# A change to a kernel

A Trainium2 kernel in raw Bass. Each change is traced through the code before it is run; then its result is given, and at the end why.

## The inputs

From the reference program:

~~~python
D_MODEL = 1024
BATCH = 1
SEQ = 1024
DEPTH = 1
GRID_W = 64
CTX_LEN = 256
D_MIX = D_MODEL
D_ATTN = D_MIX // 2
D_POOL = D_MIX - D_ATTN
MLA_HEADS = 4
QK_NOPE_DIM = 128
QK_ROPE_DIM = 64
QK_HEAD_DIM = QK_NOPE_DIM + QK_ROPE_DIM
V_HEAD_DIM = D_ATTN // MLA_HEADS
Q_LORA_RANK = 256
KV_LORA_RANK = 128
ROPE_AXIS_DIM = QK_ROPE_DIM // 2
ROPE_BASE = 10000.0
POOL_WINDOWS = (2, 4, 8, 16)
POOL_GROUPS = len(POOL_WINDOWS)
POOL_GROUP_DIM = D_POOL // POOL_GROUPS
Q_BLOCK = 128
NORM_EPS = 1e-6
OFF_CQ = 0
OFF_CKV = OFF_CQ + Q_LORA_RANK
OFF_KR = OFF_CKV + KV_LORA_RANK
OFF_GA = OFF_KR + QK_ROPE_DIM
OFF_PIN = OFF_GA + D_ATTN
OFF_GP = OFF_PIN + D_POOL
D_IN_PROJ = OFF_GP + D_POOL
DEPTH_2 = 2
N_EVEN = (DEPTH_2 + 1) // 2
N_ODD = DEPTH_2 // 2
CHUNK = 64
EPS = 1e-6
RET_HEADS = 4
RET_DV = D_MODEL // 2 // RET_HEADS
RET_DK = RET_DV
GLA_HEADS = 4
GLA_DV = D_MODEL // 2 // GLA_HEADS
GLA_DK = GLA_DV // 2
GLA_RANK = 16
GLA_TAU = 16.0
AB_IN = sum(AB_SIZES)
HGRN_DK = 128
def setup_inputs(seed=0):
    out = dict(first_inputs(seed))
    for name, value in second_inputs(seed + 1).items():
        if name != "x":
            out[name + "_2"] = value
    return out
def setup_inputs(seed=0):
    import zlib
    import numpy as np
    out = dict(_drawn_inputs(seed))
    spreads = {}
    factors = {'ctx': 6.634,
     'c_ctx': 3.5,
     'b_mod': 3.04,
     'q_lora_g': 8.0,
     'kv_lora_g': 6.098,
     'q_norm_g': 8.0,
     'k_norm_g': 8.0,
     'pool_scale': 2.733,
     'norm_mix_g_2': 2.807,
     'norm_ffn_g_2': 7.829,
     'final_norm_g_2': 8.098,
     'gla_b_a2_2': 3.723,
     'ret_norm_g_2': 21.721,
     'gla_norm_g_2': 8.0,
     'hgrn_lb_logits_2': 7.348,
     'hgrn_norm_g_2': 24.822}
    for name, (base, spread) in spreads.items():
        noise = np.random.default_rng([zlib.crc32(name.encode()), seed]).standard_normal(out[name].shape)
        drawn = base * np.exp(spread * noise) if base else spread * noise
        out[name] = __import__('jax').numpy.asarray(drawn.astype(out[name].dtype))
    for name, factor in factors.items():
        out[name] = (out[name] * factor).astype(out[name].dtype)
    return out
~~~

## The kernel

This version passes the check below. Parts that the changes do not touch are left out, as marked.

~~~python
import math
from contextlib import ExitStack, contextmanager
import numpy as np
import concourse.bass as bass
from concourse import mybir
P = 128
F32 = mybir.dt.float32
I32 = mybir.dt.int32
U32 = mybir.dt.uint32
ALU = mybir.AluOpType
ACT = mybir.ActivationFunctionType
AX = mybir.AxisListType
ds = bass.ds
D = 1024
T = 1024
CTX = 256
NT = T // P
# ... lines 18 to 21 left out
QK = NOPE + ROPE
LORA_Q, LORA_KV = 256, 128
LR = LORA_Q + LORA_KV + ROPE
KEYS = T + CTX
NK = KEYS // P
# ... lines 27 to 34 left out
WIDTHS = (256, 264, 272, 288)
# ... lines 36 to 41 left out
PAD = 16
# ... lines 43 to 70 left out
def stage(nc, name, *sems):
    handles = [nc.alloc_semaphore(f"{name}_{s}") for s in sems]
    with nc.Block() as block:
        yield (block, *handles)
    nc.clear_and_free_semaphores(handles)
    nc.all_engine_barrier()
# ... lines 77 to 79 left out
    def at(self, off, *shape):
        n = math.prod(shape)
        ap = self.t[:, off:off + n]
        if len(shape) == 2:
            return ap.rearrange("p (a b) -> p a b", a=shape[0])
        if len(shape) == 3:
            return ap.rearrange("p (a b c) -> p a b c", a=shape[0], b=shape[1])
        return ap
# ... lines 88 to 95 left out
def norm_stage(nc, g, name, src, n, eps_d, dst, scale, shift=None, rows_out=None):
    ss, sq, rs = g.small.at(0, 16), g.small.at(16, 16), g.small.at(32, 16)
    junk, xs = g.scratch.at(0, D), g.scratch.at(D, 2, D)
    with stage(nc, name, "squares", "root", "rstd", "xs", "tr", "ev", "sh", "r0", "r1") as (block, squares, root, rstd, xs_ready, tr_done, ev_done, shifted, r0, r1):
# ... lines 100 to 112 left out
        def _(act):
            with act.Fori(0, n) as t:
                nc.scalar.activation(junk, src[:, ds(t, 1), :].rearrange("p a d -> p (a d)"), ACT.Square, accum_out=ss[:, ds(t, 1)]).then_inc(squares, 1)
                act.drain()
            nc.scalar.activation(sq[:, 0:n], ss[:, 0:n], ACT.Sqrt, scale=1.0 / D, bias=g.eps[:, 0:1]).then_inc(root, 1)
        @block.vector
        def _(dve):
            dve.wait_ge(root, 1)
            nc.vector.reciprocal(rs[:, 0:n], sq[:, 0:n]).then_inc(rstd, 1)
            with dve.Fori(0, n // 2) as i:
                for b in range(2):
                    dve.wait_ge(tr_done, i * 2 + (b + 3))
                    nc.vector.tensor_tensor(dst[:, :, ds((i * 2 + b) * P, P)],
                                            g.ps[:, 2 * b:2 * b + 2, :].rearrange("p a (k t) -> p (a k) t", t=P),
                                            scale.unsqueeze(2).broadcast_to([P, KD, P]), ALU.mult).then_inc(ev_done, 1)
# ... lines 128 to 132 left out
        def _(pool):
            credit(pool, tr_done, 2)
            pool.wait_ge(rstd, 1)
            with pool.Fori(0, n // 2) as i:
                for b in range(2):
                    pool.wait_ge(tr_done, i * 2 + (b + 1))
# ... lines 139 to 143 left out
        def _(pe):
            credit(pe, ev_done, 2)
            with pe.Fori(0, n // 2) as i:
                for b in range(2):
                    pe.wait_ge(xs_ready, i * 2 + (b + 1))
                    pe.wait_ge(ev_done, i * 2 + (b + 1))
                    for k in range(KD):
                        last = nc.tensor.transpose(g.ps[:, 2 * b + k // 4, (k % 4) * P:(k % 4 + 1) * P], xs[:, b, k * P:(k + 1) * P], g.ident)
                    last.then_inc(tr_done, 1)
# ... lines 153 to 210 left out
def start_loads(nc, g, *loads):
    with nc.Block() as block:
        @block.sync
        def _(sp):
            for b, to, of in loads:
                sp.dma_start(to, of).then_inc(g.early[b], 16)
# ... lines 217 to 223 left out
        return nc.vector.tensor_copy(out, in_)
    return nc.scalar.activation(out, in_, ACT.Copy)
# ... lines 226 to 231 stand in the diff
    w = I["w_in"].rearrange("a k n -> (a k) n")
    o_ga, o_pin, o_gp = LR, LR + 512, LR + 1024
# ... lines 234 to 241 left out
    lr = A.at(35392, NK, LR)
# ... lines 243 to 249 left out
    W = T + PAD
    pt, s2, s4, inv = A.at(12288, 4, W), A.at(43584, W), A.at(44624, W), A.at(45664, T)
    wp, pscale = A.at(47424, 4, P), A.at(47936, 512)
    ss, sq, rs = g.small.at(0, NK), g.small.at(10, NK), g.small.at(20, NK)
    lss, lsq, lrs = g.small.at(30, NK, 2), g.small.at(50, NK, 2), g.small.at(70, NK, 2)
    hss, hsq, hrs = ([g.small.at(o + b, 2, HEADS) for b in (0, 90)] for o in (0, 8, 16))
    vectors = [I["b_mod"].rearrange("a d -> (a d)"), I["norm_g"].rearrange("a d -> (a d)"),
               I["q_lora_g"].rearrange("a d -> (a d)"), I["kv_lora_g"].rearrange("a d -> (a d)"),
               I["norm_mix_g_2"].rearrange("a d -> (a d)"), I["norm_ffn_g_2"].rearrange("a d -> (a d)"),
# ... lines 259 to 264 stand in the diff
    def norm_of(t):
        return ht_x[:, :, t * P:(t + 1) * P] if t < NT else ht_c[:, :, (t - NT) * P:(t - NT + 1) * P]
    def fills(i):
        before = [min(FILL, n + n // 2) for n in (i, i + 1)]
        return range(before[0], before[1] if i < NK else FILL)
# ... lines 270 to 280 stand in the diff
            def load_x(t):
                src = I["x"].rearrange("a t d -> (a t) d")[t * P:(t + 1) * P, :] if t < NT else I["ctx"].rearrange("a t d -> (a t) d")[(t - NT) * P:(t - NT + 1) * P, :]
                sp.dma_start(tile_of(t), src).then_inc(x_in[t], 16)
# ... lines 284 to 291 left out
            sp.dma_start(w_lr, blocks_of(w, 0, LR)(0)).then_inc(w_l, 16)
            for t in range(2, NK):
# ... lines 294 to 300 left out
            sp.wait_ge(xs_made, 6)
# ... lines 302 to 305 left out
            sp.wait_ge(x_tr, NK)
            sp.dma_start(w0, blocks_of(w, o_ga, 512)(0)).then_inc(w_ga, 16)
            sp.wait_ge(lr_made, NK)
            sp.dma_start(w1, blocks_of(w, o_gp, 512)(0)).then_inc(w_gp, 16)
            for j in range(FILL):
                t, half = j % NT, j // NT
                sp.wait_ge(fill_taken, j + 1)
                sp.dma_start(g.br_dram[t * P:(t + 1) * P, half * 512:(half + 1) * 512], staged[j % 2]).then_inc(br_out[j % 2], 16)
                if j == NT:
                    sp.wait_ge(fill, NT)
                    sp.dma_start(w0, blocks_of(w, o_pin, 512)(0)).then_inc(w_pin, 16)
            for i in range(2):
                sp.wait_ge(br_out[i], 16 * (FILL // 2))
            sp.wait_ge(h_tr, NK)
            sp.dma_start(wp, I["w_pool"].rearrange("a g c n -> c (a g) n")).then_inc(w_p, 16)
            sp.dma_start(pscale, rows(I["pool_scale"].rearrange("a n -> (a n)"))).then_inc(w_p, 16)
            sp.wait_ge(rope_taken, NK)
            for half in (1, 0):
                sp.dma_start(g.br[:, :, half * 512:(half + 1) * 512], g.br_dram.rearrange("(t p) d -> p t d", p=P)[:, :, half * 512:(half + 1) * 512]).then_inc(br_in, 16)
            for n, f in enumerate(F_ORDER):
                if n:
                    sp.wait_ge(pooled, n)
# ... lines 328 to 330 left out
        def _(pe):
            def turn_x(t):
                b = 2 + 2 * (t % 2)
                pe.wait_ge(xs_made, t + 1)
# ... lines 335 to 346 left out
            def turn_latents(t):
                pe.wait_ge(lat_made, t + 1)
                if t:
                    pe.wait_ge(lat_taken, t)
# ... lines 351 to 353 left out
            def products(t):
                pe.wait_ge(lat_taken, t + 1)
                if t:
                    pe.wait_ge(qk_taken, t)
                if t >= 2:
                    pe.wait_ge(nope_taken, t - 1)
                    pe.wait_ge(rope_taken, t - 1)
# ... lines 361 to 367 left out
            def turn_heads(t):
                pe.wait_ge(vals_made, t + 1)
                pe.wait_ge(qk_taken, min(t + 2, NK))
                vals, rop = vals_of[t % 2], rop_of[t % 2]
                if t + 1 == NK:
                    pe.wait_ge(nope_taken, t)
                    pe.wait_ge(rope_taken, t)
# ... lines 375 to 380 left out
            def filler(j, k0=0, k1=KD):
                t, half = j % NT, j // NT
                if k0 == 0:
# ... lines 384 to 387 left out
                    else:
                        pe.wait_ge(fill_taken, j - 1)
                for k in range(k0, k1):
                    last = nc.tensor.matmul(g.ps[:, j % 2, :], ht_x[:, k, t * P:(t + 1) * P], (w1 if half else w0)[:, k, :], start=(k == 0), stop=(k == KD - 1))
                if k1 == KD:
                    last.then_inc(fill, 1)
# ... lines 394 to 413 left out
            for t in range(NK):
# ... lines 415 to 417 left out
                if t + 2 < NK:
# ... lines 419 to 436 left out
            pe.wait_ge(lr_made, NK)
            for i in range(NK + 1):
                js = list(fills(i))
                if i < NK:
                    products(i)
                if i + 1 < NK:
                    turn_latents(i + 1)
                if 0 < i < NK and len(js) == 1:
# ... lines 445 to 453 left out
            def pooled_products(n):
                f = F_ORDER[n]
# ... lines 456 to 467 stand in the diff
                    i = 2 * n + h
                    if i < 2:
                        pe.wait_ge(fill_taken, FILL)
                    else:
                        pe.wait_ge(pin_taken, i - 1)
                    for k in range(KD):
                        last = nc.tensor.matmul(g.ps[:, h, :], w0[:, k, f * P:(f + 1) * P], ht_x[:, k, h * 512:(h + 1) * 512], start=(k == 0), stop=(k == KD - 1))
# ... lines 475 to 481 stand in the diff
            V.memset(cs, 0.0).then_inc(first, 1)
# ... lines 483 to 491 left out
            def scaled(t):
                dve.wait_ge(root, t + 1)
                V.reciprocal(rs[:, t:t + 1], sq[:, t:t + 1])
                dve.drain()
                V.tensor_scalar(xs[t % 2], tile_of(t), rs[:, t:t + 1], None, ALU.mult).then_inc(xs_made, 1)
# ... lines 497 to 514 left out
            for t in range(NK):
                modulated(t)
                if t + 2 < NK:
# ... lines 518 to 536 left out
            def take_latents(t):
# ... lines 538 to 540 left out
                V.tensor_tensor(lat, g.ps[:, 3, 0:3 * P].rearrange("p (k t) -> p k t", k=3), g.lora_g.unsqueeze(2).broadcast_to([P, 3, P]), ALU.mult).then_inc(lat_taken, 1)
# ... lines 542 to 573 left out
            def take_rope(t):
                dve.wait_ge(h_tr, t + 1)
                if t < NT:
                    V.tensor_copy(g.qr.rearrange("p h (q s) -> p s h q", s=NT)[:, t, :, :], g.ps[:, 5, 0:2 * P].rearrange("p (h t) -> p h t", h=2))
                V.tensor_copy(g.kr[:, :, t * P:(t + 1) * P], g.ps[:, 7, 0:2 * P].rearrange("p (h t) -> p h t", h=2)).then_inc(rope_taken, 1)
# ... lines 579 to 582 left out
            for i in range(NK + 1):
                if i + 1 < NK:
                    latents(i + 1)
                    take_latents(i + 1)
                if i < NK:
# ... lines 588 to 590 left out
                if i < NK:
                    heads(i)
            dve.wait_ge(w_p, 32)
            V.tensor_tensor(wp, wp, pscale.rearrange("p (g n) -> p g n", g=4), ALU.mult).then_inc(w_p_made, 1)
            dve.wait_ge(fill, FILL)
            V.memset(pt[:, :, 0:PAD // 2], 0.0)
            V.memset(pt[:, :, PAD // 2 + T:W], 0.0)
            dve.wait_ge(nope_taken, NK)
            for i in range(2):
                dve.wait_ge(br_out[i], 16 * (FILL // 2))
            def branch(n):
                f = F_ORDER[n]
                dve.wait_ge(y_done, n + 1)
# ... lines 604 to 610 stand in the diff
                dve.drain()
                cur, n, bufs, step = u, 1, (s2, s4), 0
                while n < width:
                    to = bufs[step % 2]
                    V.tensor_tensor(to[:, 0:W - 2 * n + 1], cur[:, 0:W - 2 * n + 1], cur[:, n:W - n + 1], ALU.add)
                    dve.drain()
                    cur, n, step = to, 2 * n, step + 1
                start = PAD // 2 - width // 2
                mean = bufs[step % 2][:, 0:T]
                dve.wait_ge(inv_in, 16 * (i + 1))
                V.tensor_tensor(mean, cur[:, start:start + T], inv, ALU.mult)
                dve.drain()
# ... lines 623 to 629 stand in the diff
            for v in vectors:
                n = v.shape[0] // P
# ... lines 632 to 635 left out
            act.wait_ge(first, 1)
            nc.scalar.activation(cs[:, :, 0:2].rearrange("p k j -> p j k"), g.vec[:, 0:16].rearrange("p (j k) -> p j k", j=2), ACT.Silu).then_inc(cs_made, 1)
            act.wait_ge(was_set, 1)
            def square(t):
                act.wait_ge(x_in[t], 16)
                if t >= 2:
                    act.wait_ge(x_tr, t - 1)
                nc.scalar.activation(xs[t % 2], tile_of(t), ACT.Square, accum_out=ss[:, t:t + 1])
                act.drain()
                nc.scalar.activation(sq[:, t:t + 1], ss[:, t:t + 1], ACT.Sqrt, scale=1.0 / D, bias=g.eps[:, 0:1]).then_inc(root, 1)
            def take_low_rank(t):
# ... lines 647 to 649 left out
                nc.scalar.activation(junk_l[:, 0:LORA_Q], bank[:, 0:LORA_Q], ACT.Square, scale=LORA_Q ** -0.5, accum_out=lss[:, t, 0:1])
                nc.scalar.activation(junk_l[:, LORA_Q:LORA_Q + LORA_KV], bank[:, LORA_Q:LORA_Q + LORA_KV], ACT.Square, scale=LORA_KV ** -0.5, accum_out=lss[:, t, 1:2])
                act.drain()
                nc.scalar.activation(lsq[:, t, :], lss[:, t, :], ACT.Sqrt, bias=g.eps[:, 0:1]).then_inc(lr_made, 1)
# ... lines 654 to 656 left out
            for t in range(NK):
                take_low_rank(t)
                if t + 3 < NK:
                    square(t + 3)
            def take_products(t):
# ... lines 662 to 672 left out
                for a in ((0, 1) if t < NT else (1,)):
                    for h in range(HEADS):
                        nc.scalar.activation(junk_h[:, h, :], vals[a][:, h, :], ACT.Square, accum_out=hss[t % 2][:, a, h:h + 1])
                    act.drain()
                first_of = 0 if t < NT else 1
                nc.scalar.activation(hsq[t % 2][:, first_of:2, :], hss[t % 2][:, first_of:2, :], ACT.Sqrt, scale=1.0 / QK, bias=g.eps[:, 0:1]).then_inc(h_root, 1)
            def take_nope(t):
                act.wait_ge(h_tr, t + 1)
                if t < NT:
                    nc.scalar.activation(g.qt.rearrange("p h (q s) -> p s h q", s=NT)[:, t, :, :], g.ps[:, 4, :].rearrange("p (h t) -> p h t", h=HEADS), ACT.Copy, scale=g.head_g[:, 0:1])
                nc.scalar.activation(g.kt[:, :, t * P:(t + 1) * P], g.ps[:, 6, :].rearrange("p (h t) -> p h t", h=HEADS), ACT.Copy, scale=g.head_g[:, 1:2]).then_inc(nope_taken, 1)
            def take_filler(j):
                act.wait_ge(fill, j + 1)
                if j >= 2:
                    act.wait_ge(br_out[j % 2], 16 * (j // 2))
                nc.scalar.activation(staged[j % 2], g.ps[:, j % 2, :], ACT.Silu).then_inc(fill_taken, 1)
            for i in range(NK + 1):
                js = list(fills(i))
                if i < NK:
                    take_products(i)
                if 0 < i < NK and len(js) == 1:
# ... lines 694 to 701 left out
            for i, f in enumerate(F_ORDER):
                for h in range(2):
                    act.wait_ge(pin, 2 * i + h + 1)
                    nc.scalar.activation(pt[:, f, PAD // 2 + h * 512:PAD // 2 + (h + 1) * 512], g.ps[:, h, :], ACT.Copy).then_inc(pin_taken, 1)
def attention_stage(nc, g, I):
    A = g.arena
    scale = QK ** -0.5
    R = 2 * NT
    pieces = [(0, 4), (4, 8), (8, 10)]
    wo = [A.at(8192, KD, 512), A.at(12288, KD, 512)]
    probs, pt = A.at(43584, 2, KEYS), A.at(46144, KEYS)
    brt, made = A.at(47424, KD, P), A.at(48448, KD, P)
# ... lines 714 to 721 stand in the diff
    def bank_turned(t, i):
        return 6 if t + 1 < NT else i
    def bank_out(t, n):
# ... lines 725 to 736 stand in the diff
            sp.dma_start(g.y_dram[0:SLOTS, :].rearrange("(p a) (b c) -> p (a b) c", p=P, c=ZERO_W), g.zeros.unsqueeze(1).broadcast_to([P, SLOTS // P * D // ZERO_W, ZERO_W])).then_inc(g.y_cleared, 16)
            def put_away(t):
                sp.wait_ge(xadded, 2 * t + 2)
                sp.dma_start(g.x_dram[t * P:(t + 1) * P, :], g.x[:, t, :]).then_inc(g.x_sent, 16)
            for t in range(KEPT):
                put_away(t)
                sp.wait_ge(n_taken, 2 * t + 2)
                sp.dma_start(g.ht_dram[t], made).then_inc(n_st, 16)
            sp.wait_ge(sc, R)
            for t in range(KEPT):
                sp.wait_ge(n_st, 16 * (t + 1))
                sp.dma_start(ht[:, :, t * P:(t + 1) * P], g.ht_dram[t]).then_inc(ht_in, 16)
            sp.dma_start(g.w_first, blocks_of(w_next, 1024, 512)(0)).then_inc(g.early[0], 16)
            sp.wait_ge(co_done, 2 * NT)
            sp.dma_start(wo[1], blocks_of(w_next, 2048, 512)(0)).then_inc(g.early[1], 16)
            for t in range(KEPT, NT):
                put_away(t)
# ... lines 754 to 779 stand in the diff
                if i == 0:
                    pe.wait_ge(exped, u + 1)
                if 3 * u + i:
                    pe.wait_ge(ev_done, 3 * u + i)
                for k in range(k0, k1):
                    last = nc.tensor.transpose(g.ps[:, 5, (k - k0) * P:(k - k0 + 1) * P], probs[:, a, k * P:(k + 1) * P], g.ident)
                last.then_inc(tr_done, 1)
            def values(p, a, i):
# ... lines 788 to 795 stand in the diff
                    last.then_inc(pv, 1)
            def turn_branches(t, i):
                pe.wait_ge(o_done, 4 * (t + 1))
                if i:
                    pe.wait_ge(bt_taken, 2 * t + 1)
                elif t:
                    pe.wait_ge(co_taken, 2 * t)
                for k in range(4):
                    last = nc.tensor.transpose(g.ps[:, bank_turned(t, i), k * P:(k + 1) * P], g.br[:, t, (4 * i + k) * P:(4 * i + k + 1) * P], g.ident)
                last.then_inc(bt_tr, 1)
            def project(t, n, half):
                if half == 0:
                    pe.wait_ge(w_in, 32)
                    pe.wait_ge(bt_taken, 2 * t + 2)
                    if n and t + 1 < NT:
                        pe.wait_ge(co_taken, 2 * t + 1)
                        if t:
                            pe.wait_ge(n_taken, 2 * t)
                for k in range(4 * half, 4 * half + 4):
                    last = nc.tensor.matmul(g.ps[:, bank_out(t, n), :], brt[:, k, :], wo[n][:, k, :], start=(k == 0), stop=(k == KD - 1))
                if half:
                    last.then_inc(co_done, 1)
            def turn_norm(t, i):
                pe.wait_ge(xs_made, t + 1)
                if i == 0:
                    pe.wait_ge(co_taken, min(2 * t + 3, 2 * NT))
                elif t < KEPT:
                    pe.wait_ge(n_taken, 2 * t + 1)
# ... lines 824 to 831 stand in the diff
                    if not odd and t >= 1:
                        turn_branches(t - 1, i)
# ... lines 834 to 840 left out
                if more:
                    scores(p + 1, 0)
# ... lines 843 to 845 left out
                if more:
                    scores(p + 1, 1)
                turn(p, 0, 2)
                values(p, 0, 1)
                if more:
                    scores(p + 1, 2)
# ... lines 852 to 870 left out
            pe.wait_ge(ht_in, 16 * KEPT)
            pe.wait_ge(ev_done, 6 * R)
# ... lines 873 to 875 left out
            turn_norm(last, 0)
            turn_norm(last, 1)
# ... lines 878 to 892 stand in the diff
                dve.wait_ge(tr_done, 3 * u + i + 1)
                if u:
                    dve.wait_ge(pv, u)
                V.tensor_copy(pt[:, k0 * P:k1 * P], g.ps[:, 5, 0:(k1 - k0) * P]).then_inc(ev_done, 1)
            def weighted(p, a):
                h, u, b = 2 * (p % 2) + a, 2 * p + a, p % 2
                V.reciprocal(ri[:, b, a:a + 1], sm[:, b, a:a + 1])
                dve.drain()
                dve.wait_ge(pv, u + 1)
                o = g.br[:, p // 2, h * P:(h + 1) * P]
                V.scalar_tensor_tensor(o, g.ps[:, 7, 0:P], ri[:, b, a:a + 1], o, ALU.mult, ALU.mult).then_inc(o_done, 1)
            def take_branches(t, i):
                dve.wait_ge(bt_tr, 2 * t + i + 1)
                if t:
                    dve.wait_ge(co_done, 2 * t)
                V.tensor_copy(brt[:, 4 * i:4 * i + 4, :], g.ps[:, bank_turned(t, i), :].rearrange("p (k t) -> p k t", k=4)).then_inc(bt_taken, 1)
            def residual(t, n):
                dve.wait_ge(co_done, 2 * t + n + 1)
                half, own = slice(n * 512, (n + 1) * 512), g.br[:, t, n * 512:(n + 1) * 512]
                V.tensor_tensor(own, g.ps[:, bank_out(t, n), :], g.gate_row[:, half], ALU.mult).then_inc(co_taken, 1)
                dve.drain()
                if t == 0 and n == 0:
                    dve.wait_ge(x_in, 16)
                V.tensor_tensor(g.x[:, t, half], g.x[:, t, half], own, ALU.add).then_inc(xadded, 1)
            def scaled(t):
                dve.wait_ge(root, t + 1)
                V.reciprocal(rs[:, t:t + 1], sq[:, t:t + 1])
                dve.drain()
                V.tensor_scalar(g.br[:, t, :], g.x[:, t, :], rs[:, t:t + 1], None, ALU.mult).then_inc(xs_made, 1)
            def take_norm(t, i):
                dve.wait_ge(n_tr, 2 * t + i + 1)
                if 1 <= t < KEPT:
# ... lines 925 to 931 stand in the diff
                    if not odd and t >= 1:
                        take_branches(t - 1, i)
# ... lines 934 to 936 left out
                beside(0)
                take(p, 0, 1)
# ... lines 939 to 947 stand in the diff
                take(p, 1, 2)
                if t >= 1:
# ... lines 950 to 962 left out
        @block.scalar
# ... lines 964 to 975 stand in the diff
                act.drain()
                nc.scalar.activation(sq[:, t:t + 1], ss[:, t:t + 1], ACT.Sqrt, scale=1.0 / D, bias=g.eps[:, 0:1]).then_inc(root, 1)
            exps(0, 0)
            exps(0, 1)
            for p in range(R):
                if p % 2 == 0 and p >= 4:
                    norm(p // 2 - 2)
                if p + 1 < R:
# ... lines 984 to 987 left out
def project_one_reader(nc, g, name, K, groups, w_src, nb, wbufs, evac, early=(), write_after=None):
# ... lines 989 to 991 left out
    with stage(nc, name, "w0", "w1", "mm", "ev") as (block, w0, w1, mm, ev):
# ... lines 993 to 1006 left out
        def _(pe):
            for b, n in early_by:
                pe.wait_ge(g.early[b], n)
            with pe.Fori(0, nb // 2) as i:
                for b in range(2):
                    pe.wait_ge(landed[b], i * 16 + 16)
                    for j in range(G):
                        pe.wait_ge(ev, i * (2 * G) + (b * G + j + 1))
# ... lines 1015 to 1019 left out
        def _(dve):
# ... lines 1021 to 1023 left out
            with dve.Fori(0, nb // 2) as i:
                for b in range(2):
                    for j in range(G):
                        dve.wait_ge(mm, i * (2 * G) + (b * G + j + 1))
                        evac(0, i * 2 + b, j, g.ps[:, j % NB, :]).then_inc(ev, 1)
# ... lines 1029 to 1035 left out
def ffn_stage(nc, g, I, xt):
# ... lines 1037 to 1064 left out
    def hidden_of(i, j, t, k0=0, k1=K):
# ... lines 1066 to 1089 left out
    with stage(nc, "ffn", *names) as (block, w0, w1, mm, silu, hidden, s_made, t_made, pm, p1_made, g0_silu, g1_silu, taken, hid, x_low, x_high, b11, b21, b22, b12, b21_again, piece, piece_used, combined, summed, dn_done, xadded, root, xs_made, n_tr, n_taken):
# ... lines 1091 to 1246 left out
        def _(dve):
# ... lines 1248 to 1296 left out
            def sum_tokens(n, parts=((0, 8), (8, K))):
# ... lines 1298 to 1300 left out
                for k0, k1 in parts:
                    one, two, op = LEFT[m]
                    to, one, two = sum_of(n, k0, k1), hidden_of(*one, t, k0, k1), hidden_of(*two, t, k0, k1)
# ... lines 1304 to 1309 left out
            def add(n):
# ... lines 1311 to 1316 left out
                for i, j, op in TO[m]:
                    to = g.x[:, (2 - i) * 4 + t, (j - 1) * 512:j * 512]
# ... lines 1319 to 1416 left out
def mixer_zero_stage(nc, g, I):
# ... lines 1418 to 1426 left out
    wb, wg, wo = [A.at(8192, KD, 512), A.at(12288, KD, 512)], [A.at(24576, KD, 512), A.at(28672, KD, 512)], [A.at(12288, KD, 512), A.at(8192, KD, 512)]
# ... lines 1428 to 1506 left out
    with stage(nc, "m0", *names) as (block, consts, pos_in, w0, w1, wg0, wg1, wo0, wo1, mm, cleared, alone_taken, alone_out, firsts, taken, s_made, t_made, v_made, x_home, ba_taken, b_taken, zed, ln_made, la_made,
# ... lines 1508 to 1512 left out
        w_in, wg_in, wo_in, z_in = (w0, w1), (wg0, wg1), (wo0, wo1), (z_in0, z_in1)
        v_out, b_out, q_out, t_out, k_out = (vout0, vout1), (bout0, bout1), (qout0, qout1), (tout0, tout1), (kout0, kout1, kout2)
        @block.sync
        def _(sp):
# ... lines 1517 to 1531 left out
            def store_pair(block, n):
                before = 0 if block == "av" else 6
                for i in (1, 0):
                    sp.wait_ge(v_made, before + 2 * n + 2 - i)
                    to = z[tiles_of[block][n] + 4 * i]
# ... lines 1537 to 1609 left out
        def _(pe):
# ... lines 1611 to 1688 left out
            def scores(c, i):
                n = score_turn(c, i)
                pair_free(n)
                if i == 0:
                    pe.wait_ge(z_in[c % 2], 16 * (c // 2 + 1))
                    for h in range(H):
                        last = nc.tensor.matmul(g.ps[:, 2 * (n % 2) + h % 2, h // 2 * P:(h // 2 + 1) * P], part(c, KT, H, P)[:, h, :], part(c, QT, H, P)[:, h, :], start=True, stop=True)
                elif i == 1:
                    for h in range(H):
                        r0 = 64 * (h % 2)
                        last = nc.tensor.matmul(g.ps[:, 2 * (n % 2) + h % 2, h // 2 * P:(h // 2 + 1) * P], part(c, BK, F, P)[r0:r0 + 64, h // 2, :], part(c, BQ, F, P)[r0:r0 + 64, h // 2, :], start=True, stop=True)
                else:
                    lev, keys = level(c, i - 1), keys_of(LEVELS[i - 2])
                    pe.wait_ge(ql_made, lev + 1)
                    for h in range(H):
                        r0 = 64 * (h % 2)
                        last = nc.tensor.matmul(g.ps[0:keys, 2 * (n % 2) + h % 2, h // 2 * HALF:(h // 2 + 1) * HALF], kl[lev % 2][r0:r0 + 64, h // 2, 0:keys], ql[lev % 2][r0:r0 + 64, h // 2, :], start=True, stop=True)
                last.then_inc(sc, 1)
# ... lines 1707 to 1761 left out
            def out(c):
# ... lines 1763 to 1769 left out
                for h in range(H):
                    to = g.ps[:, 4, h * P:(h + 1) * P]
# ... lines 1772 to 2395 left out
def mixer_one_stage(nc, g, I):
# ... lines 2397 to 2465 left out
    with stage(nc, "m1", *names) as (block, const_in, ht_out, wg0, wg1, w0, w1, wc0, wc1, wq0, wq1, wq2, wq3, s_made, t_made, pm, p1_made, taken, mm, bound, bounds, ln1, y_made, f_taken, ln2, lf_made,
# ... lines 2467 to 2470 left out
        wg_in, w_in, wc_in = (wg0, wg1), (w0, w1), (wc0, wc1)
        q_out, v_out, w_q = (qout0, qout1), (vout0, vout1), (wq0, wq1, wq2, wq3)
        q_in, v_in, h_in, x_in, x_stored = (q_in0, q_in1), (v_in0, v_in1), (h_in0, h_in1), (x_in0, x_in1), (x_st0, x_st1)
# ... lines 2474 to 2561 left out
        def _(pe):
            def scores(c, i):
                n = S * c + i
                if n >= 2:
                    pe.wait_ge(picked, n - 1)
                if i < 2:
                    pe.wait_ge(kc_made, c + 1)
                    pe.wait_ge(q_in[c % 2], 16 * (c // 2 + 1))
                    for h in range(4):
                        last = nc.tensor.matmul(g.ps[:, n % 2, h * P:(h + 1) * P], kc[c % 2][:, 4 * i + h, :], q[c % 2][:, 4 * i + h, :], start=True, stop=True)
                else:
                    lev, keys = level(c, i - 1), keys_of(LEVELS[i - 2])
                    pe.wait_ge(ql_made, lev + 1)
                    for h in range(H):
                        last = nc.tensor.matmul(g.ps[0:keys, n % 2, h * HALF:(h + 1) * HALF], kl[lev % 2][:, h, 0:keys], ql[lev % 2][:, h, :], start=True, stop=True)
                last.then_inc(sc, 1)
# ... lines 2578 to 2642 left out
            def out(c):
# ... lines 2644 to 2651 left out
                for h in range(H):
                    to = g.ps[:, 4 + h // 4, (h % 4) * P:(h % 4 + 1) * P]
# ... lines 2654 to 3247 left out
def router(nc, g, S, sems):
    iotas, consts, steps, tokens, topped, exped, weighed, counted, cols_made, ids, tabled, listed = sems
# ... lines 3250 to 3255 left out
    posf, col, block, w12 = S.at(720, C), S.at(736, C), S.at(752, C), S.at(768, NT, 2)
# ... lines 3257 to 3365 left out
def expert_stage(nc, g, I, A, x, grow, out):
# ... lines 3367 to 3369 left out
    HT = UNIT // 2
# ... lines 3371 to 3404 left out
    with stage(nc, "moe", *names) as (block, *handles):
# ... lines 3406 to 3410 left out
        early_in, x_in = (ye0, ye1, ye2, ye3), (xi0, xi1)
# ... lines 3412 to 3527 left out
        def _(dve):
# ... lines 3529 to 3619 left out
            def scale(t):
# ... lines 3621 to 3664 left out
            def up_sum(u, h, n):
                raw, t = wup[h % 2], sums_for(h)
                b11, b12, b21, b22 = (raw[:, k * HALF:(k + 1) * HALF, m * 256:(m + 1) * 256] for k in range(2) for m in range(2))
                to, left, right = {1: (t[0], b12, b11), 3: (t[2], b22, b12), 2: (t[1], b22, t[0]), 4: (t[3], b21, t[1])}[n]
# ... lines 3669 to 3702 left out
            def quarters(u, h, n):
                to, of_bank = (gate, upv)[h % 2], lambda b: g.ps[:, b, 0:2 * HT].rearrange("p (f n) -> p f n", n=HT)[:, :, 0:n]
                return lambda t, c: to[:, 4 * t + 2 * c:4 * t + 2 * c + 2, 0:n], of_bank, firsts[h % 2][:, :, 0:n]
            def low_left(u, h, n):
                to, bank, first = quarters(u, h, n)
# ... lines 3708 to 3711 left out
            def middle(u, h, n):
                to, bank, first = quarters(u, h, n)
# ... lines 3714 to 3717 left out
            def the_others(u, h, n):
                to, bank, first = quarters(u, h, n)
# ... lines 3720 to 3881 left out
        def _(pe):
# ... lines 3883 to 3997 left out
            def of_width(j):
                first = upto[j + 1] if j + 1 < len(WIDTHS) else 0
# ... lines 4000 to 4017 left out
    g.qt, g.qr = A.at(16448, HEADS, T), A.at(20544, 2, T)
    g.kt, g.kr, g.v = A.at(22592, HEADS, KEYS), A.at(27712, 2, KEYS), A.at(30272, NK, 512)
    g.br = A.at(35392, NT, D)
# ... lines 4021 to 4038 left out
        g.ps = psum
# ... lines 4040 to 4043 left out
        g.small = Arena(sb("small", 136))
# ... lines 4045 to 4096 left out
~~~

## The check

Each version is built for the chip and then run in the instruction-level simulator with its race detector on. The run must end, and the outputs must be finite and agree with the reference within bounds. A version can fail by a data race, a semaphore race, a deadlock, NaN or inf, wrong values, a read of memory that it has not written, or a refusal by the build. The simulator fills memory that was never written with NaN and refuses most reads of bytes that still belong to an earlier tile. The race detector takes semaphore waits and drains, with what follows from them, as order. Queue order serves between TensorE's matmuls and transposes, except in the row-tile case below; on another engine it does not order a compute instruction's write after an earlier compute instruction's read, whatever the distance. It also counts as data races, when nothing orders them, two engines on one PSUM bank and 32-partition quadrant, reads included; two matmuls from different row tiles of one tiling mode into one bank and quadrant; and two Pool instructions in which different Q7 cores both read or both write the same 16 partitions, the cores being counted from each operand's start partition. A wait on an engine's compute instruction covers its earlier compute instructions. Most reads of SBUF or PSUM bytes last written under another tensor's name are refused, padding included.

## Change 1, to the kernel above

~~~diff
--- before.py
+++ after.py
@@ -226,6 +226,19 @@
 def blocks_of(w, c0, width):
     v = w.rearrange("(k p) n -> p k n", p=P)
     return lambda n: v[:, :, ds(c0 + n * width, width)] if not isinstance(n, int) else v[:, :, c0 + n * width:c0 + (n + 1) * width]
+def head_scores(g, a):
+    return g.ps.rearrange("p a n -> p (a n)")[:, a * KEYS:(a + 1) * KEYS]
+def nope_scores(nc, g, p, a, k0, n):
+    h, t = 2 * (p % 2) + a, p // 2
+    return nc.tensor.matmul(head_scores(g, a)[:, k0:k0 + n], g.qt[:, h, t * P:(t + 1) * P], g.kt[:, h, k0:k0 + n], start=True, stop=False)
+def rope_scores(nc, g, p, a, k0, n):
+    t, r = p // 2, slice(64 * a, 64 * a + 64)
+    return nc.tensor.matmul(head_scores(g, a)[:, k0:k0 + n], g.qr[r, p % 2, t * P:(t + 1) * P], g.kr[r, p % 2, k0:k0 + n], start=False, stop=True)
+def score_blocks(nc, g, p, i):
+    for a in range(2):
+        nope_scores(nc, g, p, a, 256 * a + 512 * i, 512)
+    for a in range(2):
+        rope_scores(nc, g, p, a, 256 * a + 512 * i, 512)
 def front_stage(nc, g, I):
     A = g.arena
     w_mod = I["w_mod"].rearrange("a (k p) n -> k p (a n)", p=P)
@@ -259,6 +272,7 @@
                I["hgrn_lb_logits_2"].rearrange("a d -> (a d)"), I["gla_b_a2_2"].rearrange("a d -> (a d)"),
                I["q_norm_g"].rearrange("a d -> (a d)")[0:NOPE], I["k_norm_g"].rearrange("a d -> (a d)")[0:NOPE]]
     F_ORDER = (3, 2, 1, 0)
+    g.last_pool = (F_ORDER[-1], pt[:, F_ORDER[-1], PAD // 2:PAD // 2 + T], wp[:, F_ORDER[-1], :])
     FILL = 2 * NT
     def tile_of(t):
         return x[:, t, :] if t < NT else ctx[:, t - NT, :]
@@ -270,11 +284,11 @@
     names = ("cvec", "rest", "x0", "x1", "x2", "x3", "x4", "x5", "x6", "x7", "x8", "x9", "m0", "m1", "m2", "m3", "m4", "m5", "m6", "m7", "m_gate", "w_l", "w_ga", "w_gp", "w_pin",
              "w_q", "axial", "w_p", "inv_in", "br_in", "set", "c_tr", "c_made", "cs_made", "r_tr", "r_made", "mm", "rows", "mod_tr", "mods", "g_rows", "g_cols", "g_tr", "g_mm", "g_row", "gate_done",
              "squares", "root", "xs_made", "x_tr", "ht_made", "lr_mm", "lr_made", "lat_made", "lat_tr", "lat_taken", "qk_mm", "qk_taken", "h_root", "vals_made", "h_tr", "nope_taken", "rope_taken",
-             "fill", "fill_taken", "br0", "br1", "pin", "pin_taken", "w_p_made", "pooled", "y_done", "y_taken", "first")
+             "fill", "fill_taken", "br0", "br1", "pin", "pin_taken", "w_p_made", "pooled", "y_done", "y_taken", "first", "half_scored")
     with stage(nc, "front", *names) as (block, cvec, rest, x0, x1, x2, x3, x4, x5, x6, x7, x8, x9, m0, m1, m2, m3, m4, m5, m6, m7, m_gate, w_l, w_ga, w_gp, w_pin,
              w_q, axial, w_p, inv_in, br_in, was_set, c_tr, c_made, cs_made, r_tr, r_made, mm, rows_made, mod_tr, mods, g_rows, g_cols, g_tr, g_mm, g_row, gate_done,
              squares, root, xs_made, x_tr, ht_made, lr_mm, lr_made, lat_made, lat_tr, lat_taken, qk_mm, qk_taken, h_root, vals_made, h_tr, nope_taken, rope_taken,
-             fill, fill_taken, br0, br1, pin, pin_taken, w_p_made, pooled, y_done, y_taken, first):
+             fill, fill_taken, br0, br1, pin, pin_taken, w_p_made, pooled, y_done, y_taken, first, half_scored):
         x_in, m_in, br_out = (x0, x1, x2, x3, x4, x5, x6, x7, x8, x9), (m0, m1, m2, m3, m4, m5, m6, m7), (br0, br1)
         @block.sync
         def _(sp):
@@ -456,12 +470,23 @@
                 pe.wait_ge(pooled, n + 1)
                 if n == 0:
                     pe.wait_ge(w_p_made, 1)
-                    pe.wait_ge(lat_taken, NK)
+                    pe.wait_ge(nope_taken, NK)
+                    pe.wait_ge(rope_taken, NK)
                 else:
                     pe.wait_ge(y_taken, n)
                 for t in range(NT):
-                    last = nc.tensor.matmul(g.ps[:, 2 + t // 4, (t % 4) * P:(t % 4 + 1) * P], pt[:, f, PAD // 2 + t * P:PAD // 2 + (t + 1) * P], wp[:, f, :], start=True, stop=True)
+                    last = nc.tensor.matmul(g.ps[:, 6 + t // 4, (t % 4) * P:(t % 4 + 1) * P], pt[:, f, PAD // 2 + t * P:PAD // 2 + (t + 1) * P], wp[:, f, :], start=True, stop=True)
                 last.then_inc(y_done, 1)
+            def first_scores():
+                pe.wait_ge(pin_taken, 2 * len(F_ORDER))
+                pe.wait_ge(lat_taken, NK)
+                for i in range(2):
+                    score_blocks(nc, g, 0, i)
+                nope_scores(nc, g, 0, 0, 1024, 256)
+                rope_scores(nc, g, 0, 0, 1024, 256).then_inc(half_scored, 1)
+                nope_scores(nc, g, 0, 1, 0, 256)
+                pe.wait_ge(half_scored, 1)
+                rope_scores(nc, g, 0, 1, 0, 256)
             pe.wait_ge(w_pin, 16)
             for n, f in enumerate(F_ORDER):
                 for h in range(2):
@@ -475,7 +500,7 @@
                     last.then_inc(pin, 1)
                 if n:
                     pooled_products(n - 1)
-            pooled_products(3)
+            first_scores()
         @block.vector
         def _(dve):
             V = nc.vector
@@ -604,7 +629,7 @@
                 if n == 0:
                     dve.wait_ge(br_in, 32)
                 to = g.br[:, :, 512 + f * P:512 + (f + 1) * P]
-                V.tensor_tensor(to, to, g.ps[:, 2:4, :].rearrange("p a (t n) -> p (a t) n", n=P), ALU.mult).then_inc(y_taken, 1)
+                V.tensor_tensor(to, to, g.ps[:, 6:8, :].rearrange("p a (t n) -> p (a t) n", n=P), ALU.mult).then_inc(y_taken, 1)
             for i, f in enumerate(F_ORDER):
                 u, width = pt[:, f, :], WINDOWS[f]
                 dve.wait_ge(pin_taken, 2 * (i + 1))
@@ -623,7 +648,6 @@
                 V.tensor_tensor(u[:, PAD // 2:PAD // 2 + T], mean, u[:, PAD // 2:PAD // 2 + T], ALU.subtract).then_inc(pooled, 1)
                 if i:
                     branch(i - 1)
-            branch(3)
         @block.scalar
         def _(act):
             r = 0
@@ -714,8 +738,8 @@
     ht = A.at(16384, KD, T)
     mx, nm, sm, ri = (g.small.at(4 * i, 2, 2) for i in range(4))
     ss, sq, rs = (g.small.at(16 + NT * i, NT) for i in range(3))
-    flat = g.ps.rearrange("p a n -> p (a n)")
-    head_scores = [flat[:, a * KEYS:(a + 1) * KEYS] for a in range(2)]
+    f_last, pooled, w_pool = g.last_pool
+    shared = g.small.at(44, 2)
     KEPT = NT - 2
     w = I["w_out"].rearrange("a k n -> (a k) n")
     w_next = I["ab_w_in_2"].rearrange("a k n -> (a k) n")
@@ -725,12 +749,13 @@
         return 6 if t + 1 < NT else 2 + n
     def bank_norm(t, i):
         return 6 if t < KEPT else ((4, 6) if t == KEPT else (0, 1))[i]
-    names = ("w_in", "x_in", "sc", "halved", "neg", "exped", "tr", "ev", "pv", "o_done", "bt_tr", "bt_taken", "co_done", "co_taken", "xadded", "root", "xs_made", "n_tr", "n_taken", "n_st", "ht_in")
-    with stage(nc, "attn", *names) as (block, w_in, x_in, sc, halved, neg, exped, tr_done, ev_done, pv, o_done, bt_tr, bt_taken, co_done, co_taken, xadded, root, xs_made, n_tr, n_taken, n_st, ht_in):
+    names = ("w_in", "x_in", "sc", "halved", "neg", "exped", "tr", "ev", "pv", "o_done", "bt_tr", "bt_taken", "co_done", "co_taken", "xadded", "root", "xs_made", "n_tr", "n_taken", "n_st", "ht_in", "y_done", "y_taken")
+    with stage(nc, "attn", *names) as (block, w_in, x_in, sc, halved, neg, exped, tr_done, ev_done, pv, o_done, bt_tr, bt_taken, co_done, co_taken, xadded, root, xs_made, n_tr, n_taken, n_st, ht_in, y_done, y_taken):
         @block.sync
         def _(sp):
-            for n in range(2):
-                sp.dma_start(wo[n], blocks_of(w, 0, 512)(n)).then_inc(w_in, 16)
+            sp.dma_start(wo[0], blocks_of(w, 0, 512)(0)).then_inc(w_in, 16)
+            sp.wait_ge(y_done, 1)
+            sp.dma_start(wo[1], blocks_of(w, 0, 512)(1)).then_inc(w_in, 16)
             sp.dma_start(g.x, I["x"].rearrange("a (t p) d -> p (a t) d", p=P)).then_inc(x_in, 16)
             sp.wait_ge(x_in, 16)
             sp.dma_start(g.y_dram[SLOTS:SLOTS + 1, :].rearrange("a (b c) -> a b c", c=ZERO_W), g.zeros[0:1, :].unsqueeze(1).broadcast_to([1, D // ZERO_W, ZERO_W])).then_inc(g.y_cleared, 16)
@@ -754,26 +779,21 @@
             sp.wait_ge(ht_in, 16 * KEPT)
         @block.tensor
         def _(pe):
-            def nope(p, a, k0, n):
-                h, t = 2 * (p % 2) + a, p // 2
-                nc.tensor.matmul(head_scores[a][:, k0:k0 + n], g.qt[:, h, t * P:(t + 1) * P], g.kt[:, h, k0:k0 + n], start=True, stop=False)
-            def rope(p, a, k0, n):
-                t, r = p // 2, slice(64 * a, 64 * a + 64)
-                return nc.tensor.matmul(head_scores[a][:, k0:k0 + n], g.qr[r, p % 2, t * P:(t + 1) * P], g.kr[r, p % 2, k0:k0 + n], start=False, stop=True)
             def scores(p, i):
-                if i == 0 and p:
+                if i == 0:
                     pe.wait_ge(exped, 2 * p)
                 if i < 2:
-                    nope(p, 0, 512 * i, 512)
-                    nope(p, 1, 256 + 512 * i, 512)
-                    rope(p, 0, 512 * i, 512)
-                    rope(p, 1, 256 + 512 * i, 512)
+                    score_blocks(nc, g, p, i)
                 else:
-                    nope(p, 0, 1024, 256)
-                    rope(p, 0, 1024, 256).then_inc(halved, 1)
-                    nope(p, 1, 0, 256)
-                    pe.wait_ge(halved, p + 1)
-                    rope(p, 1, 0, 256).then_inc(sc, 1)
+                    nope_scores(nc, g, p, 0, 1024, 256)
+                    rope_scores(nc, g, p, 0, 1024, 256).then_inc(halved, 1)
+                    nope_scores(nc, g, p, 1, 0, 256)
+                    pe.wait_ge(halved, p)
+                    rope_scores(nc, g, p, 1, 0, 256).then_inc(sc, 1)
+            def last_pooled_product():
+                for t in range(NT):
+                    last = nc.tensor.matmul(g.ps[:, 6 + t // 4, (t % 4) * P:(t % 4 + 1) * P], pooled[:, t * P:(t + 1) * P], w_pool, start=True, stop=True)
+                last.then_inc(y_done, 1)
             def turn(p, a, i):
                 u = 2 * p + a
                 k0, k1 = pieces[i]
@@ -788,8 +808,11 @@
                 h, u = 2 * (p % 2) + a, 2 * p + a
                 k0, k1 = pieces[i]
                 pe.wait_ge(ev_done, 3 * u + i + 1)
-                if i == 0 and u:
-                    pe.wait_ge(o_done, u)
+                if i == 0:
+                    if u:
+                        pe.wait_ge(o_done, u)
+                    else:
+                        pe.wait_ge(y_taken, 1)
                 for k in range(k0, k1):
                     last = nc.tensor.matmul(g.ps[:, 7, 0:P], pt[:, k * P:(k + 1) * P], g.v[:, k, h * P:(h + 1) * P], start=(k == 0), stop=(k == NK - 1))
                 if i == 2:
@@ -824,8 +847,7 @@
                 for k in range(4):
                     last = nc.tensor.transpose(g.ps[:, bank_norm(t, i), k * P:(k + 1) * P], g.br[:, t, (4 * i + k) * P:(4 * i + k + 1) * P], g.ident)
                 last.then_inc(n_tr, 1)
-            for i in range(3):
-                scores(0, i)
+            last_pooled_product()
             for p in range(R):
                 t, odd, more = p // 2, p % 2, p + 1 < R
                 def beside(i):
@@ -878,15 +900,25 @@
         @block.vector
         def _(dve):
             V = nc.vector
-            def maxima(p):
+            def maximum(p, a):
                 b = p % 2
-                dve.wait_ge(sc, p + 1)
+                if p:
+                    dve.wait_ge(sc, p)
                 if p >= 2:
-                    dve.wait_ge(exped, 2 * (p - 1))
-                for a in range(2):
-                    V.tensor_reduce(mx[:, b, a:a + 1], head_scores[a], AX.X, ALU.max)
-                dve.drain()
-                V.tensor_scalar(nm[:, b, :], mx[:, b, :], -scale, None, ALU.mult).then_inc(neg, 1)
+                    dve.wait_ge(exped, 2 * (p - 1) + a - 1)
+                if a == 0:
+                    V.tensor_reduce(mx[:, b, 0:1], head_scores(g, 0), AX.X, ALU.max)
+                    V.tensor_reduce(shared[:, b:b + 1], head_scores(g, 1)[:, 0:256], AX.X, ALU.max)
+                    dve.drain()
+                    V.tensor_scalar(nm[:, b, 0:1], mx[:, b, 0:1], -scale, None, ALU.mult).then_inc(neg, 1)
+                else:
+                    V.tensor_reduce(mx[:, b, 1:2], head_scores(g, 1)[:, 256:KEYS], AX.X, ALU.max)
+                    dve.drain()
+                    V.tensor_scalar(nm[:, b, 1:2], mx[:, b, 1:2], shared[:, b:b + 1], -scale, ALU.max, ALU.mult).then_inc(neg, 1)
+            def last_branch():
+                to = g.br[:, :, 512 + f_last * P:512 + (f_last + 1) * P]
+                dve.wait_ge(y_done, 1)
+                V.tensor_tensor(to, to, g.ps[:, 6:8, :].rearrange("p a (t n) -> p (a t) n", n=P), ALU.mult).then_inc(y_taken, 1)
             def take(p, a, i):
                 u = 2 * p + a
                 k0, k1 = pieces[i]
@@ -925,7 +957,9 @@
                     dve.wait_ge(n_st, 16 * t)
                 to = made[:, 4 * i:4 * i + 4, :] if t < KEPT else ht[:, 4 * i:4 * i + 4, t * P:(t + 1) * P]
                 V.tensor_tensor(to, g.ps[:, bank_norm(t, i), :].rearrange("p (k t) -> p k t", k=4), g.mix_g[:, 4 * i:4 * i + 4].unsqueeze(2).broadcast_to([P, 4, P]), ALU.mult).then_inc(n_taken, 1)
-            maxima(0)
+            maximum(0, 0)
+            maximum(0, 1)
+            last_branch()
             for p in range(R):
                 t, odd = p // 2, p % 2
                 def beside(i):
@@ -939,9 +973,11 @@
                 beside(1)
                 take(p, 0, 2)
                 if p + 1 < R:
-                    maxima(p + 1)
+                    maximum(p + 1, 0)
                 weighted(p, 0)
                 take(p, 1, 0)
+                if p + 1 < R:
+                    maximum(p + 1, 1)
                 if not odd and t >= 2:
                     scaled(t - 2)
                 take(p, 1, 1)
@@ -964,12 +1000,12 @@
         def _(act):
             def exps(p, a):
                 b, u = p % 2, 2 * p + a
-                act.wait_ge(neg, p + 1)
+                act.wait_ge(neg, 2 * p + a + 1)
                 if p:
                     act.wait_ge(tr_done, 3 * (u - 2) + 3)
                 if p >= 2:
                     act.wait_ge(o_done, u - 3)
-                nc.scalar.activation(probs[:, a, :], head_scores[a], ACT.Exp, bias=nm[:, b, a:a + 1], scale=scale, accum_out=sm[:, b, a:a + 1]).then_inc(exped, 1)
+                nc.scalar.activation(probs[:, a, :], head_scores(g, a), ACT.Exp, bias=nm[:, b, a:a + 1], scale=scale, accum_out=sm[:, b, a:a + 1]).then_inc(exped, 1)
             def norm(t):
                 act.wait_ge(xadded, 2 * t + 2)
                 nc.scalar.activation(g.br[:, t, :], g.x[:, t, :], ACT.Square, accum_out=ss[:, t:t + 1])
~~~

### Trace

1. Hunks in order.
   - `head_scores`, `nope_scores`, `rope_scores`, `score_blocks` become module functions over `g.ps` (banks 0-4), `g.qt/qr/kt/kr`.
   - `g.last_pool` keeps views of `pt[:,0,8:1032]` and `wp[:,0,:]`.
   - Front gains semaphore `half_scored`.
   - `pooled_products` moves from banks 2-3 to 6-7 and waits `nope_taken`, `rope_taken` at n=0. `first_scores` is added.
   - `pooled_products(3)` and `branch(3)` go; `branch` reads banks 6:8.
   - Attention unpacks `g.last_pool` and adds `shared = g.small.at(44, 2)` plus `y_done`, `y_taken`. SP waits `y_done` before loading `wo[1]`.
   - PE `scores` counts shift by one; `last_pooled_product` is new; `values` waits `y_taken`.
   - DVE `maxima` splits into `maximum(p, a)`; `last_branch` is new. ACT `exps` waits `neg` at `2*p+a+1`.

2. Score geometry. Head 0 covers flat columns 0-1279 (banks 0, 1, first half of 2). Head 1 covers 1280-2559 (second half of 2, banks 3, 4). `score_blocks` i=0: a=0 at 0-511, bank 0; a=1 at 1280+256=1536-2047, bank 3. i=1: banks 1 and 4. The tail: 1024-1279 and 1280-1535, both bank 2. No matmul crosses a bank, and the nope/rope order equals the removed code.

3. Do the tail's two ropes collide? They use rows 0-63 and 64-127, different row tiles, in bank 2. The first increments `half_scored` and `pe.wait_ge(half_scored, 1)` stands before the second. Nope(1) with start=True clears bank 2's bits after rope(0) was issued. The Trainium skill's PSUM page says first_mm clears bits, not data, and matmuls complete in order, so head 0's finished sums stay. The second rope adds on nope(1)'s set bits. Closed.

4. Are banks 0-4 free for `first_scores`? Banks 0 and 1 were last read by ACT's pin copies: `pe.wait_ge(pin_taken, 2 * len(F_ORDER))` is 8, all of them. Bank 3: `lat_taken, NK`. Bank 4: `take_nope` reads it, and `pooled_products(0)`, earlier on PE, waited `nope_taken` 10. Bank 2: its last reader is DVE's `modulated`, whose calls all come before the `take_latents` calls, so `lat_taken, NK` covers it too. Operands: qt, kt written before `nope_taken`, qr, kr before `rope_taken`, both at 10. Closed.

5. Banks 6-7 in front. `take_nope` reads 6, `take_rope` reads 7; both waits at 10 precede product 0. Products 1 and 2 wait `y_taken` 1 and 2. DVE: i=1 branch(0), i=2 branch(1), i=3 branch(2); y_done reaches 3, y_taken 3. `branch(2)` reading 6-7 beside scores in 0-4 shares no bank. No wait for a fourth product remains in front.

6. Is the end of front enough order for the attention stage? `maximum(0, ·)` waits nothing, and the last front rope has no increment. Between them stand the Block's end, the clear and `nc.all_engine_barrier()`. The builder's code for the Block's end is not printed. However, front already left a completion to it: DVE's final `y_taken` increment had no waiter before the clear. That needs DVE to finish at the Block's end. That a matmul is covered the same way is an inference, the residual risk. Whether anything runs between the two stages is in lines left out.

7. Saved operands. pt is 12288-16447, so the pooled view is 12296-13319; w_pool is 47424-47551. What overwrites them in attention? `wo[0]` is 8192-12287, clear. `wo[1]` is 12288-16383: `sp.wait_ge(y_done, 1)` comes first. probs is 43584-46143 and attention's pt 46144-47423, both clear. `brt` 47424-48447: first written in `take_branches(0, 0)`, after DVE's `last_branch` waited `y_done`. Ht starts at 16384, beyond. The final subtract wrote u in front, before the stage's end. Closed.

8. `last_pooled_product` writes banks 6, 7 at once; the readers in front are behind the stage boundary. DVE waits `y_done` 1, reads, increments `y_taken`. PE's next write of bank 7 is `values(0,0,0)`, which waits `y_taken` 1. Bank 6 is next written by `turn_branches(0, ·)` behind `o_done` 4, which DVE increments later than `last_branch`. That wait also covers the g.br columns 512-639 which that transpose reads. `residual` later rewrites them, with drains between. Closed.

9. PE counts. `scores(1,0)` waits `exped` 2, both exps of p=0. `scores(1,2)`: halved becomes 1, waits `halved, p` = 1; sc becomes 1, and `maximum(1, ·)` waits `sc` 1. Middle p=7: exped 14, halved 7, sc 7. Last p=15: exped 30, halved 15, sc 15. No call with p=0 is left, so no off-by-one.

10. `maximum` slots. `nm[:, b, a]` of p was last read by exps(p-2, a), completion number 2(p-2)+a+1 = 2p+a-3. The wait is `2 * (p - 1) + a - 1` = 2p+a-3. Equal for both a; p=2: 1 and 2. neg: (p,0) gives 2p+1, (p,1) gives 2p+2, matching `2 * p + a + 1`.

11. DVE hazards. Is `shared` read stale? It is written in `maximum(p,0)`, followed by `dve.drain()`, then read as a pointer scalar in `maximum(p,1)`. Its rewrite at p+2 comes after the drain in `maximum(p+1,0)`. mx columns likewise. The value is max(mx, shared) times -scale over keys 256-1279 and 0-255: the full row. `shared` occupies small 44-45; mx..ri take 0-15, ss/sq/rs 16-39, small holds 136. Closed.

12. Does ACT now meet DVE in a bank? After neg 2p+1, exps(p,0) reads banks 0-2. DVE meanwhile reads `head_scores(g, 1)[:, 256:KEYS]`, banks 3-4. Head 1's part of bank 2 was reduced before the drain and that neg. exps(p,1), banks 2-4, waits neg 2p+2. PE rewrites only after exped 2p+2. `last_branch` reads 6-7. Clean.

13. Deadlock from placing `maximum(p+1,1)` after `take(p,1,0)`? That take needs turn(p,1,0), which needs exped 2p+2, ev_done and nothing of p+1's neg. `scaled(t-2)` needs root from `norm(p//2 - 2)`, which ACT issues before exps(p+1, ·). At the start: DVE maximum(0,0) lets exps(0,0) go, PE's pooled product needs nothing, SP's wait clears. At p=15 both maxima are skipped. PE lines 852-870 are left out, but the visible waits make no cycle.

14. w_in still sums to 32 before `project`; x_in is merely later, with its wait kept at `residual(0,0)`. Both names tuples match their unpacking order.

15. Weighing: no fault was found. The riskiest new access is DVE's unwaited read of scores left in PSUM by front; it closes by the stage's end and `nc.all_engine_barrier()`, on the inference of step 6. Next comes the two-engine split of bank 2, closed by reducing the shared half before the first neg. The forecast is that the version passes.

Verdict before the run: it passes the check (chance of passing: 87 in 100).

### Result

The version deadlocked.

~~~text
DeadlockException: Deadlock detected!
simulate(): machine quiescent with 7 timeline(s) still parked — deadlock:
  The program has branches, so an instruction said to be still to come may never run.
  Core 0: SP is stuck at I-1935 (EventSemaphore, just before kernel.py:773): attn_sc (Sem111) is 15 and must be >= 16. Everything found on this core that adds to it has run; PE I-3256 (Matmult, kernel.py:236) is the last in program order.
  Core 0: DVE is stuck at I-4212 (TensorTensor, kernel.py:959): attn_n_tr (Sem126) is 14 and must be >= 15. PE I-3437 (Matmult, kernel.py:848) would add 1, but comes 13 instructions after I-3423, where PE is stuck; 1 more instruction would add to it.
  Core 0: ACT is stuck at I-4376 (EventSemaphore, just after kernel.py:1013): barrier_Pool_Activation_PE_DVE_SP_release (Sem97) is 0 and must be >= 1. PL I-4385 (EventSemaphore, just before kernel.py:75) would add 4, but comes 1 instruction after I-4384, where PL is stuck; 9 more instructions would add to it.
  Core 0: PE is stuck at I-3423 (EventSemaphore, just before kernel.py:896): early0 (Sem102) is 0 and must be >= 16. SP I-1947 (DMACopy, kernel.py:774) would add 16, but comes 7 instructions after I-1935, where SP is stuck; 3 more instructions would add to it.
  Core 0: PL is stuck at I-4384 (EventSemaphore, just before kernel.py:75): barrier_Pool_Activation_PE_DVE_SP_gather (Sem96) is 1 and must be >= 4. ACT I-4388 (Drain, just before kernel.py:2283) would add 1, but comes 1 instruction after I-4376, where ACT is stuck; 38 more instructions would add to it.
~~~

## Trying a fix

The message leaves SP with attn_sc at 15 and needing 16, every increment having run. In attention, `sc` rises only in `rope_scores(nc, g, p, 1, 0, 256).then_inc(sc, 1)`. The change replaced the three `scores(0, i)` calls by `first_scores` in front, which never increments `sc`, so only p = 1 to 15 count: 15 in all. SP kept `sp.wait_ge(sc, R)` with R = 16. It therefore never reaches the `g.early[0]` load on which PE waits at early0, and DVE in turn lacks attn_n_tr 15; ACT and PL stand at the barrier. The repair must wait for the last real score product before `ht` overwrites `g.qt`, `g.qr` and `g.kt`. That is count R - 1. An extra increment would instead shift `maximum`'s waits. The other printed counts of `sc` and `halved` were already shifted.

~~~diff
--- before.py
+++ after.py
@@ -768,5 +768,5 @@
                 sp.wait_ge(n_taken, 2 * t + 2)
                 sp.dma_start(g.ht_dram[t], made).then_inc(n_st, 16)
-            sp.wait_ge(sc, R)
+            sp.wait_ge(sc, R - 1)
             for t in range(KEPT):
                 sp.wait_ge(n_st, 16 * (t + 1))
~~~

The fifteenth increment belongs to `scores(15, 2)`, the last reader of the queries and keys that `ht` overwrites, and it covers PE's earlier instructions. SP then reaches its loads into `ht` and `g.w_first`, which frees PE and DVE. The count protects the same product as before. The remaining risk is a race or wrong value later in the run that the deadlock hid, or an order that rests on left-out lines; this weighs little. Chance of passing: 90 in 100.

The patched version passed the check.

The run confirms that 15 is reachable and that the deadlock is gone, with no race or wrong value behind it; the patched version was not run on a chip. The patch cures the fault. It gives up no part of the change and adds no order, since `sp.wait_ge(sc, R - 1)` still waits for the last product of `scores(15, 2)` before `ht` is loaded. No other printed wait on `sc` needs mending. Two sentences of the try need correcting. Of the keys, `ht` reaches only columns 22592-24575, in heads 0 and 1 of `g.kt`, whose last reader is p = 14; what p = 15 still reads under `ht` is the queries. An extra increment of `sc` would shift `maximum`'s waits only if it came before the last of them is met; one on a PE matmul after `scores(15, 2)` would not.

## Why change 1 failed

The rule comes from the code: for a semaphore that `stage` allocates, a wait target must be reachable from the increments left in that stage. Before the change, `for i in range(3): scores(0, i)` supplied the one increment of `sc` that the loop's `scores(p + 1, ...)` calls do not, so the target R was met. A chip would hang too: nothing else in the stage adds to `sc`.

The trace in hindsight. Step 9 went wrong by stopping short. It counted correctly, "Last p=15: exped 30, halved 15, sc 15", but compared that only with the waits in `scores` and `maximum`. It did not look for other waiters on `sc`. The SP block holds `sp.wait_ge(sc, R)` with `R = 2 * NT`, unchanged by the diff, and 15 against 16 settles the case. Its closing "so no off-by-one" is therefore false for the stage as a whole.

Step 13's "the visible waits make no cycle" does not rule out a deadlock, since a wait whose target is out of reach parks its engine without any cycle. Its sentence on SP covered only the start, "SP's wait clears", meaning `y_done`. Step 14 took up `w_in` and `x_in` and passed over the later SP waits. Step 15's "no fault was found" rests on these.

Step 6's inference about the stage's end played no part in this failure; the patched version keeps that order and passed the check.

To carry over. When a change takes increments out of a stage, for example by moving one trip of a loop into another stage, recount every semaphore that they raised, and compare the new final value with each wait on it on every engine, including waits in unchanged context lines.
